# A change to a kernel

A Trainium2 kernel in raw Bass. Each change is traced through the code before it is run; then its result is given, and at the end why.

## The inputs

From the reference program:

~~~python
D_MODEL = 1024
BATCH = 1
SEQ = 512
DEPTH = 2
DEC_BATCH = 1
DEC_SEQ = 64
PAST_LEN = 512
CHUNK = 64
Q_BLOCK = 128
EPS = 1e-6
D_RNN = D_MODEL
LRU_BLOCKS = 16
LRU_BLOCK_W = D_RNN // LRU_BLOCKS
CONV_W = 4
LRU_C = 8.0
N_HEADS = 16
NOPE_DIM = 64
ROPE_DIM = 32
QK_DIM = NOPE_DIM + ROPE_DIM
V_DIM = D_MODEL // N_HEADS
Q_LORA = 384
KV_LORA = 256
ROPE_BASE = 10000.0
N_MEM = 256
MEM_HEADS = 4
MEM_HEAD_DIM = D_MODEL // MEM_HEADS
D_FF = 2816
N_EXPERTS = 8
TOP_K = 2
EXPERT_FF = 1024
N_DENSE = (DEPTH + 1) // 2
N_MOE = DEPTH // 2
SPLIT_POINTS = (D_RNN, 2 * D_RNN, 2 * D_RNN + Q_LORA, 2 * D_RNN + Q_LORA + KV_LORA,
                2 * D_RNN + Q_LORA + KV_LORA + ROPE_DIM, 2 * D_RNN + Q_LORA + KV_LORA + ROPE_DIM + D_MODEL)
IN_COLS = 2 * D_RNN + Q_LORA + KV_LORA + ROPE_DIM + 2 * D_MODEL
kernel_name = 'hybrid_rglru_mla_stream_step'
~~~

The reference program's inputs, by name, type and shape:

~~~text
x_prompt: float32 [1, 512, 1024]
x_sample: float32 [1, 64, 1024]
cache_ckv: float32 [2, 1, 512, 256]
cache_krope: float32 [2, 1, 512, 32]
cache_mem_k: float32 [2, 1, 256, 4, 256]
cache_mem_v: float32 [2, 1, 256, 4, 256]
state_lru: float32 [2, 1, 1024]
state_conv: float32 [2, 1, 3, 1024]
mem_prompt: float32 [1, 256, 1024]
norm_mix: float32 [2, 1024]
w_in: float32 [2, 1024, 4768]
conv_w: float32 [2, 4, 1024]
conv_b: float32 [2, 1024]
lru_wa: float32 [2, 16, 64, 64]
lru_ba: float32 [2, 1024]
lru_wi: float32 [2, 16, 64, 64]
lru_bi: float32 [2, 1024]
lru_lambda: float32 [2, 1024]
q_lat_norm: float32 [2, 384]
w_uq: float32 [2, 384, 1536]
kv_lat_norm: float32 [2, 256]
w_uk: float32 [2, 256, 1024]
w_uv: float32 [2, 256, 1024]
q_head_norm: float32 [2, 96]
k_head_norm: float32 [2, 96]
w_out: float32 [2, 1024, 1024]
norm_mem: float32 [2, 1024]
mem_in_norm: float32 [2, 1024]
w_mq: float32 [2, 1024, 1024]
w_mk: float32 [2, 1024, 1024]
w_mv: float32 [2, 1024, 1024]
w_mo: float32 [2, 1024, 1024]
mq_head_norm: float32 [2, 256]
mk_head_norm: float32 [2, 256]
norm_ffn: float32 [2, 1024]
ffn_w1: float32 [1, 1024, 2816]
ffn_w3: float32 [1, 1024, 2816]
ffn_w2: float32 [1, 2816, 1024]
moe_router: float32 [1, 1024, 8]
moe_router_b: float32 [1, 8]
moe_w1: float32 [1, 8, 1024, 1024]
moe_w3: float32 [1, 8, 1024, 1024]
moe_w2: float32 [1, 8, 1024, 1024]
~~~

## The kernel

This version passes the check below. Parts that the changes do not touch are left out, as marked.

~~~python
from contextlib import ExitStack
import concourse.bass as bass
from concourse import mybir
F32 = mybir.dt.float32
F32R = mybir.dt.float32r
I32 = mybir.dt.int32
U32 = mybir.dt.uint32
ALU = mybir.AluOpType
ACT = mybir.ActivationFunctionType
AX_X = mybir.AxisListType.X
P = 128
D = 1024
C = D // P
# ... lines 14 to 26 left out
BLOCKS = 16
RING = 6
SPLITS = 3
LATE = BLOCKS - 2
# ... lines 31 to 67 left out
    def n(self):
        return self.at()
    def slot(self, ring):
        assert self.i is None or self.per % ring == 0, (self.per, ring)
        return (self.k - 1) % ring
    def use(self, ring, each):
        v = ((self.k - 1) // ring + 1) * each
        return v if self.i is None else self.i * (self.per // ring * each) + v
PER = {
    ('mix', 'pe'): dict(unit=4, acc=8, xc_lo=1, tp=8),
    ('att', 'pe'): dict(q_lo=4, acc=18, v_lo=2, tp=40, p01=4, q_sq=4, p23=4, ka=2, unit=2),
    ('out', 'pe'): dict(unit=2, acc=4),
    ('mem', 'pe'): dict(unit=6, acc=16, mk=2, mc_in=2, tp=12, mq_sq=4, mq_lo=2, pm=2, pms=2),
    ('dense', 'pe'): dict(unit=12, acc=24, hidden=4),
    ('mix', 'act'): dict(acc=8, unit=4, xc=1, g_z=1, tp=8, g_gelu=1, lru_w=1),
    ('att', 'act'): dict(acc=18, s_max=8, tp=40, unit=2, mix_sum=2, v_lo=2),
    ('out', 'act'): dict(acc=4, unit=2),
    ('mem', 'act'): dict(unit=6, acc=16, mc_in=2, tp=12, s_max=4, mem_place=2),
    ('dense', 'act'): dict(acc=24, unit=12, f_hid=4),
    ('mix', 'dve'): dict(acc=8, dve_step=14, unit=4, bd_hi=1, xc_hi=1, g_sq=1, g_th=1, gatt=1, tp=8, lru_t=2, lru_a=2, lru_sqrt=1, grec=1),
    ('att', 'dve'): dict(acc=18, dve_step=84, p_exp=8, tp=40, k_sum=2, q_sq=4, q_hi=4, tp_hi=28, unit=2, mix_hi=2),
    ('out', 'dve'): dict(acc=4, unit=2, x_hi=4, x_sq=4, sq_sum=4),
    ('mem', 'dve'): dict(unit=6, acc=16, mem_place=2, mk_sq=4, dve_step=48, vm_hi=4, mq_hi=4, tp=12, tp_hi=10, p_exp=4, acc_hi=4),
    ('dense', 'dve'): dict(acc=24, unit=12, f_th=4, dve_step=4, f_hi=4, hidden=4),
}
def expert_units():
    up = lambda b: [(b, w, pair) for pair in range(4) for w in ("moe_w1", "moe_w3")]
    down = lambda b: [(b, "moe_w2", pair) for pair in range(4)]
# ... lines 96 to 104 stand in the diff
    return sum(raw_place(k) == raw_place(n) for k in range(n)) + 1
def raw_before(n):
    return max((k for k in range(n) if raw_place(k) == raw_place(n)), default=None)
# ... lines 108 to 114 stand in the diff
    return ap.rearrange("p (c n) -> p c n", n=UW)
def stream_step_kernel(nc, ins, outs):
    ctx = ExitStack()
    with ctx:
        top = [(nc.sbuf_base + 31) // 32 * 32]
        def at(name, shape, dt, offset):
            return nc.alloc_sbuf_tensor_at(name, shape, dt, offset=offset)
        def nbytes(shape):
            n = 4
            for k in shape[1:]:
                n *= k
            return (n + 31) // 32 * 32
        def fixed(name, shape, dt=F32):
            t = at(name, shape, dt, top[0])
            top[0] += nbytes(shape)
            return t
        X = fixed("X", [P, C, T])
        RAW0 = top[0]
        RAW = fixed("RAW", [P, 2, UNIT])
        WH = fixed("WH", [P, 2, UNIT], F32R)
        WL = fixed("WL", [P, 2, UNIT], F32R)
        VF = lambda kt, n, r=P: RAW[0:r, kt // 6, UA + kt % 6 * P:UA + (kt % 6 + n) * P]
        PT = fixed("PT", [P, C, DEPTH * ROWS])
        ident = fixed("ident", [P, P])
        ones = fixed("ones", [P, P])
        MK = fixed("MK", [1, 2 * P], F32R)
        SQ = fixed("SQ", [P, T])
        SQT = fixed("SQT", [P, T])
# ... lines 143 to 147 left out
        LAM = fixed("LAM", [P, C, 8])
# ... lines 149 to 161 left out
            def put(name, shape, dt=F32):
                t = at(name, shape, dt, o[0])
                o[0] += nbytes(shape)
                assert o[0] <= end, (name, o[0], end)
                ends[name] = o[0]
                return t
            return put
        put = region(A0, B0)
        XH, XL = put("XH", [P, C, T], F32R), put("XL", [P, C, T], F32R)
        put = region(B0, W0)
        YH, YL = put("YH", [P, C, T], F32R), put("YL", [P, C, T], F32R)
        put = region(B0, W0)
        REC, TGA = put("REC", [P, C, T]), put("TGA", [P, C, T])
        put = region(B0, W0)
        TOK = put("TOK", [P, TT, D])
        put = region(W0)
        PST = put("PST", [DEPTH * ROWS, D])
        put = region(W0)
# ... lines 180 to 190 left out
        put = region(W0)
# ... lines 192 to 198 left out
        put = region(A0, B0)
# ... lines 200 to 202 left out
        put = region(rest)
# ... lines 204 to 209 left out
        put = region(A0, B0)
# ... lines 211 to 216 left out
        put = region(W0)
        MTH, MTL = put("MTH", [P, C, N_MEM], F32R), put("MTL", [P, C, N_MEM], F32R)
        GMK = put("GMK", [P, MEM_D])
        QF = put("QF", [P, 2, T])
        PM = at("PM", [P, 4, N_MEM], F32, ends["GMK"])
        VMH, VML = put("VMH", [P, 2, 2, MEM_D], F32R), put("VML", [P, 2, 2, MEM_D], F32R)
        KMH, KML = put("KMH", [P, 2, 2, N_MEM], F32R), put("KML", [P, 2, 2, N_MEM], F32R)
        QMH, QML = put("QMH", [P, 2, T], F32R), put("QML", [P, 2, T], F32R)
        MEM = at("MEM", [P, 2, D], F32, ends["QML"])
        MC = at("MC", [P, 2, 2, MEM_D], F32, ends["QML"])
        MF = at("MF", [P, 2, MEM_D], F32, ends["QML"] + nbytes([P, 4, MEM_D]))
        MV = at("MV", [P, 2, MEM_D], F32, ends["QML"] + nbytes([P, 6, MEM_D]))
        PMH, PML = put("PMH", [P, 2, T], F32R), put("PML", [P, 2, T], F32R)
        put = region(W0)
        H1 = put("H1", [P, 2, T])
        TH = put("TH", [P, 2, T])
        GR = put("GR", [P, T])
        SO = [put("SO0", [8, D])]
        put = region(A0, B0)
        XG = put("XG", [P, C, T])
        put = region(A0, B0)
        WH3, WL3 = put("WH3", [P, UNIT], F32R), put("WL3", [P, UNIT], F32R)
        SELT = [put("SELT0", [P, T], F32R)]
        put = region(W0)
        XN_AT = W0
        XN = put("XN", [P, TT, D])
        LT = put("LT", [P, P])
        XB_AT = ends["LT"]
        XB = put("XB", [P, 2, D])
# ... lines 246 to 253 stand in the diff
        RB = put("RB", [P, EXPERTS])
        IOT = put("IOT", [P, P])
        LG = put("LG", [P, 6, TT, EXPERTS])
        LI = put("LI", [P, TT, EXPERTS], U32)
        MR = put("MR", [P, TT + 1, EXPERTS])
        RANK = put("RANK", [P, TT + 1, EXPERTS])
        FAR = put("FAR", [P, TT, EXPERTS])
        CM = put("CM", [P, EXPERTS, EXPERTS])
        NB = put("NB", [P, 4, EXPERTS])
        EB = put("EB", [P, EXPERTS])
        EBI = put("EBI", [P, EXPERTS], I32)
        PS = put("PS", [P, TOP_K, TT])
        PSI = put("PSI", [P, TOP_K, TT], I32)
        PSB = put("PSB", [P, 2, TOP_K, TT])
        GA = put("GA", [P, 4, TT])
        GB = put("GB", [P, 2, TT])
        GM = put("GM", [P, 2, TOP_K, TT])
        put = region(B0 + nbytes([P, TT, D]), W0)
        XT_AT = B0 + nbytes([P, TT, D])
        XTH, XTL = put("XTH", [P, C, P], F32R), put("XTL", [P, C, P], F32R)
        YB = put("YB", [P, 2, D])
        FINAL = [(at("YH0", [P, D], F32R, XB_AT), at("YL0", [P, D], F32R, XB_AT + 4 * D)),
                 (at("YH1", [P, D], F32R, XT_AT), at("YL1", [P, D], F32R, XT_AT + 4 * D))]
        SPLIT = [(WH[:, 0], WL[:, 0]), (WH[:, 1], WL[:, 1]), (WH3[:], WL3[:])]
        XL_AT = B0 - 2 * 4 * UNIT
        RING_AT = [XL_AT, XL_AT + 4 * UNIT, RAW0, RAW0 + 4 * UNIT, XN_AT, XN_AT + 4 * UNIT]
        MW = [at("MW%d" % k, [P, 2, D], F32, offset) for k, offset in enumerate(RING_AT)]
        XS = nc.dram_tensor("dispatched", [BLOCKS * P, D], F32)
        YS = nc.dram_tensor("returned", [BLOCKS * P, D], F32)
        ACC = ctx.enter_context(nc.psum_tensor("ACC", [P, 2, 2, 512], F32))
        TP = ctx.enter_context(nc.psum_tensor("TP", [P, 4, 512], F32))
# ... lines 285 to 303 left out
        def _(pe):
# ... lines 305 to 313 left out
            def open_tp():
                m = t.next("tp")
                pe.wait_ge(s["tp_free"], m.n)
                return TP[:, m.slot(4)]
# ... lines 318 to 364 left out
            for layer in range(DEPTH):
# ... lines 366 to 379 left out
                for n in (UW, UW, LAT - 2 * UW):
                    wh, wl = (unit3(w) for w in weights())
                    for pair in ((0, 1), (2, 3), (4,)):
                        bank = open_acc()
                        for h, tt in enumerate(pair):
# ... lines 385 to 416 left out
                def keys_and_values(wkv):
                    for tiles in ((0, 1, 2, 3), (5, 6, 7, 8), (4,)):
                        bank = open_acc()
                        for k, kt in enumerate(tiles):
# ... lines 421 to 454 left out
                def turn_probabilities(blocks):
                    bank = open_tp()
                    for k, src in enumerate(blocks):
# ... lines 458 to 473 left out
                def attend(head, w, first=False, last=False):
                    following = not (last and head == 1)
# ... lines 476 to 492 left out
                    if following:
# ... lines 494 to 496 left out
                    if following:
# ... lines 498 to 511 left out
                    if head == 1 and following:
# ... lines 513 to 520 left out
                for i in t.loop(3, **PER["att", "pe"]):
                    for pair in range(2):
# ... lines 523 to 533 left out
                for pair in range(4):
                    bank = open_tp()
                    for c in range(2):
                        for mt in range(2):
                            mm = nc.tensor.transpose(bank[:, (c * 2 + mt) * P:(c * 2 + mt + 1) * P],
                                                     MEM[:, mt, (pair * 2 + c) * P:(pair * 2 + c + 1) * P], ident[:, :])
                    mm.then_inc(s["tp_ready"], 1)
                pe.wait_ge(s["tp_free"], t.last("tp", 4))
                for i in t.loop(2, **PER["mem", "pe"]):
                    for head in range(2):
# ... lines 544 to 592 left out
                        for mt, turn in enumerate((nc.tensor.matmul, nc.tensor.transpose)):
# ... lines 594 to 596 left out
                        for dc in range(2):
                            bank = open_acc()
                            for which, (b, cols, n) in enumerate(((0, slice(0, SEQ), SEQ), (1, slice(SEQ, T), NEW))):
# ... lines 600 to 610 left out
                def ffn_piece(tiles):
                    for pair in range(tiles // 2):
# ... lines 613 to 627 left out
                else:
# ... lines 629 to 649 left out
                        mm.then_inc(s["acc_ready"], 1)
                    bank = open_tp()
                    pe.wait_ge(s["chosen"], 1)
                    marks = MR[:].rearrange("p t e -> p (t e)")
                    nc.tensor.matmul(bank[:, 0:(TT + 1) * EXPERTS], LT[:, :], marks, start=True, stop=False)
                    for back in range(1, TT + 1):
                        mm = nc.tensor.matmul(bank[:, back * EXPERTS:(TT + 1) * EXPERTS], ones[:, :], marks[:, 0:(TT + 1 - back) * EXPERTS],
                                              start=False, stop=back == TT)
                    mm.then_inc(s["tp_ready"], 1)
                    pe.wait_ge(s["acc_free"], t.last("acc", 2))
                    pe.wait_ge(s["outc"], layer + 1)
                    bank = open_acc()
                    for c in range(C):
                        mm = nc.tensor.transpose(bank[0:8, c // 4, (c % 4) * P:(c % 4 + 1) * P], OUTC[:, c, :], ident[:, :])
                    mm.then_inc(s["acc_ready"], 1)
                    for tt in range(TT):
                        bank = open_acc()
                        for c in range(C):
                            mm = nc.tensor.transpose(bank[0:rows(tt), c // 4, (c % 4) * P:(c % 4 + 1) * P],
                                                     X[:, c, tt * P:tt * P + rows(tt)], ident[:, :])
                        mm.then_inc(s["acc_ready"], 1)
                    pe.wait_ge(s["acc_free"], t.last("acc", 2))
                    pe.wait_ge(s["tp_free"], t.last("tp", 4))
                    for j in range(2):
                        pe.wait_ge(s["sel"], j + 1)
                        bank = open_acc()
                        for tt in range(TT):
                            n = rows(tt)
# ... lines 678 to 691 stand in the diff
                        wh, wl = (w.rearrange("p (j h n) -> p j h n", j=2, h=2) for w in SPLIT[n % SPLITS])
                        for j in range(2):
                            for h in range(2):
                                c = 2 * pair + j
                                mm = product(out[:, h, :], (lhs[0][:, c, :], lhs[1][:, c, :]), (wh[:, j, h, :], wl[:, j, h, :]),
                                             c == 0, c == last)
                        mm.then_inc(s["m_used"], 1)
                    def expert_up(b):
                        pe.wait_ge(s["m_xt"], b + 1)
                        if b:
                            pe.wait_ge(s["m_gated"], b)
                        for key in ups(b):
# ... lines 704 to 713 stand in the diff
                            pe.wait_ge(s["m_y"], b)
                        down_piece(b, range(4))
                    def turn_block(src):
                        for c in range(C):
                            mm = nc.tensor.transpose(TP[:, c // 4, (c % 4) * P:(c % 4 + 1) * P], src[:, c * P:(c + 1) * P], ident[:, :])
                        return mm
                    def turn_input(b):
                        pe.wait_ge(s["xb%d" % (b % 2)], 16 * (b // 2 + 1))
                        if b >= 2:
                            pe.wait_ge(s["m_gt"], b - 1)
                        turn_block(XB[:, b % 2, :]).then_inc(s["m_xb"], 1)
                    def turn_hidden(b):
                        pe.wait_ge(s["m_gated"], b + 1)
                        pe.wait_ge(s["m_xt"], min(b + 2, BLOCKS))
                        turn_block(HG).then_inc(s["m_gb"], 1)
                    def back_to_tokens(j):
                        high, low = FINAL[j]
                        for tt in range(TT):
                            n = j * TT + tt
                            if n >= 2:
                                pe.wait_ge(s["c_free"], n - 1)
                            for h in range(2):
                                out, mine = ACC[0:rows(tt), n % 2, h, :], SELT[j][:, tt * P:tt * P + rows(tt)]
                                nc.tensor.matmul(out, mine, high[:, h * 512:(h + 1) * 512], start=True, stop=False)
                                mm = nc.tensor.matmul(out, mine, low[:, h * 512:(h + 1) * 512], start=False, stop=True)
                            mm.then_inc(s["c_done"], 1)
                    turn_input(0)
                    for b in range(BLOCKS):
                        expert_up(b)
                        if b + 1 < BLOCKS:
# ... lines 744 to 747 left out
                    pe.wait_ge(s["m_gt"], BLOCKS)
                    pe.wait_ge(s["m_y"], BLOCKS - 1)
                    down_piece(BLOCKS - 1, (0, 1))
                    back_to_tokens(0)
                    down_piece(BLOCKS - 1, (2, 3))
                    pe.wait_ge(s["m_y"], BLOCKS)
                    back_to_tokens(1)
        @block.scalar
        def _(act):
            t = Tally(act)
            fn = nc.scalar.activation
            def split_high(n=UNIT):
# ... lines 760 to 762 left out
                fn(WH[:, k, 0:n], RAW[:, k, 0:n], ACT.Copy).then_inc(s["w_hi"], 1)
# ... lines 764 to 770 left out
            def prepare(m, c, row, to=XH):
                emptied(m)
                fn(row_of(to, c), row_of(X, c), ACT.Copy, scale=gain_of(c, row)).then_inc(s["x_hi"], 1)
                fn(SQT[:], row_of(X, c), ACT.Square).then_inc(s["x_sq"], 1)
            def turned(parts):
                m = t.next("tp")
                act.wait_ge(s["tp_ready"], m.n)
                todo = parts(TP[:, m.slot(4)])
                for k, (out, src, *gain) in enumerate(todo):
                    ins_ = fn(out, src, ACT.Copy, **({"scale": gain[0]} if gain else {}))
                    if k == len(todo) - 1:
                        ins_.then_inc(s["tp_hi"], 1)
            def turned_acc(parts):
# ... lines 784 to 786 left out
                for k, (out, src, *gain) in enumerate(todo):
                    ins_ = fn(out, src, ACT.Copy, **({"scale": gain[0]} if gain else {}))
                    if k == len(todo) - 1:
                        ins_.then_inc(s["acc_hi"], 1)
            def output_projection(row, to=XH):
                for i in t.loop(2, **PER["out", "act"]):
                    for u in range(2):
                        for f, m in enumerate(unit_tiles()):
# ... lines 795 to 803 left out
            for layer in range(DEPTH):
# ... lines 805 to 811 left out
                for i in t.loop(C // 2, **PER["mix", "act"]):
                    unit_tiles()
                    fn(BDH[:], BD[:, :, bass.ds(i * 2, 2), :], ACT.Copy).then_inc(s["bd_hi"], 1)
                    act.wait_ge(s["xc"], t.next("xc").n)
                    fn(XCH[:], XC[:], ACT.Copy).then_inc(s["xc_hi"], 1)
# ... lines 817 to 821 left out
                    pair = TGA[:, bass.ds(i * 2, 2), :]
                    fn(pair, pair, ACT.Tanh, scale=0.5).then_inc(s["gatt"], 1)
                    for f in range(2):
                        for gate, dst in enumerate((TR, TI)):
                            for h in range(2):
                                m = t.next("tp")
                                act.wait_ge(s["tp_ready"], m.n)
                                fn(dst[:, f, h * (CONV // 2):(h + 1) * (CONV // 2)], TP[:, m.slot(4), 0:CONV // 2], ACT.Tanh,
# ... lines 830 to 832 left out
                    for f in range(2):
                        sp, neg = (LAM[:, bass.ds(i * 2 + f, 1), j] for j in (0, 3))
                        fn(LU[:, f, :], TR[:, f, :], ACT.Tanh, bias=sp, scale=sp).then_inc(s["lru_t"], 1)
# ... lines 836 to 853 left out
                def values_high(first):
                    if not first:
                        act.wait_ge(s["tp_ready"], t.last("tp"))
                    fn(key_tiles(VH, 0, 6), VF(0, 6), ACT.Copy)
                    fn(key_tiles(VH, 6, 3), VF(6, 3), ACT.Copy).then_inc(s["v_hi"], 1)
                def keys_out(first=False):
                    if not first:
                        act.wait_ge(s["v_lo"], t.next("v_lo").n)
                    for n, kt in enumerate((0, 5, 4)):
# ... lines 863 to 867 left out
                        if kt == 4:
                            fn(VF(4, 1, NEW), bank[0:NEW, 0, P:2 * P], ACT.Copy)
                            fn(key_tiles(KF, 4, 1, NEW), bank[0:NEW, 0, 0:P], ACT.Copy).then_inc(s["acc_free"], 1)
                        else:
                            kv = bank.rearrange("p h (t n) -> p (h t) n", n=UW)
                            if kt == 0:
                                fn(VF(0, 4).rearrange("p (t n) -> p t n", n=P), kv[:, :, P:UW], ACT.Copy)
                            else:
                                fn(VF(5, 1), kv[:, 0, P:UW], ACT.Copy)
                                fn(VF(6, 3).rearrange("p (t n) -> p t n", n=P), kv[:, 1:4, P:UW], ACT.Copy)
                            fn(KF[:, kt:kt + 4].rearrange("p t a b -> p t (a b)"), kv[:, :, 0:P], ACT.Copy).then_inc(s["acc_free"], 1)
                    act.wait_ge(s["acc_free"], m.at(2))
                    fn(KA[:, :, :, 0:NOPE], KF[:], ACT.Square).then_inc(s["k_sq"], 1)
                def queries_high():
# ... lines 882 to 886 left out
                    fn(QTH[:], SQ[:], ACT.Copy).then_inc(s["q_hi"], 1)
# ... lines 888 to 900 left out
                def mixed_high(tile):
                    act.wait_ge(s["mix_sum"], t.next("mix_sum").n)
                    fn(YH[:, bass.ds(tile, 1), :], AO[:].rearrange("p (a b) -> p a b", a=1), ACT.Copy, scale=0.25)\
                        .then_inc(s["mix_hi"], 1)
                def attend(head, tile=None, first=False, last=False, split=UA):
                    following = not (last and head == 1)
# ... lines 907 to 913 left out
                    if following:
# ... lines 915 to 919 left out
                    if following:
# ... lines 921 to 929 left out
                    if head == 1 and following:
# ... lines 931 to 941 left out
                for i in t.loop(3, **PER["att", "act"]):
                    for pair in range(2):
                        attend(1)
                        attend(0, tile=i * 2 + pair)
# ... lines 946 to 962 left out
                for i in t.loop(2, **PER["mem", "act"]):
                    for head in range(2):
# ... lines 965 to 975 left out
                        fn(VMH[:, 0], MV[:], ACT.Copy).then_inc(s["vm_hi"], 1)
                        act.wait_ge(s["mc_in"], t.next("mc_in").at(0, 32))
                        fn(VMH[:, 1], MC[:, :, 1, :], ACT.Copy).then_inc(s["vm_hi"], 1)
                        for dc in range(2):
                            emptied(t.next("acc"))
                            fn((SQ, SQT)[dc][:], QF[:, dc, :], ACT.Square).then_inc(s["mq_sq"], 1)
                            fn(QMH[:, dc, :], QF[:, dc, :], ACT.Copy, scale=PT[:, dc, base + R_MQ:base + R_MQ + 1])\
# ... lines 983 to 1004 left out
                def hidden_tiles(tiles):
                    for pair in range(tiles // 2):
# ... lines 1007 to 1009 left out
                        act.wait_ge(s["f_hid"], t.next("f_hid").n)
                        fn(YH[:, 2 * pair:2 * pair + 2, :], H1[:], ACT.Copy).then_inc(s["f_hi"], 1)
                if layer == 0:
                    for i in t.loop(2, **PER["dense", "act"]):
                        hidden_tiles(8)
                        for k in range(4):
                            unit_tiles()
                    hidden_tiles(6)
                    for k in range(4):
                        for f, m in enumerate(unit_tiles()):
                            prepare(m, 2 * k + f, ROWS + R_MIX)
                    t.skip("acc", 1)
                else:
                    t.skip("tp", 3)
                    act.wait_ge(s["rt"], 1)
                    for tt in range(TT):
                        m = t.next("acc")
                        act.wait_ge(s["acc_ready"], m.n)
                        r = rows(tt)
                        fn(XN[0:r, tt, :].rearrange("p (a n) -> p a n", a=2), ACC[0:r, m.slot(2)], ACT.Copy, scale=rt[0:r, tt:tt + 1])\
                            .then_inc(s["acc_free"], 1)
                        act.wait_ge(s["acc_free"], m.at(2))
                        act.sem_inc(s["xn"], 1)
                    act.wait_ge(s["lg_diff"], 1)
                    fn(GA[:, 2, :], GA[:, 2, :], ACT.Exp).then_inc(s["lg_exp"], 1)
                    pairs = lambda two_banks: two_banks.rearrange("p a n -> p (a n)")
                    def halve(keys):
                        for key in keys:
# ... lines 1038 to 1044 stand in the diff
                        fn(XTH[:].rearrange("p c n -> p (c n)"), pairs(TP[:, 0:2]), ACT.Copy).then_inc(s["m_xh"], 1)
                    def gate_tanh(b):
                        act.wait_ge(s["m_used"], PLACE[b, "moe_w3", 3] + 1)
                        if b:
                            act.wait_ge(s["m_gated"], b)
                        fn(HT[:], pairs(ACC[:, 0]), ACT.Tanh, scale=0.5).then_inc(s["m_th"], 1)
                    def hidden_turned(b):
# ... lines 1052 to 1059 stand in the diff
                            fn(FINAL[b - LATE][0][:], pairs(TP[:, 2:4]), ACT.Copy).then_inc(s["m_yh"], 1)
                        else:
                            if b >= 2:
                                act.wait_ge(s["ys%d" % (b % 2)], 16 * (b // 2))
                            fn(YB[:, b % 2, :], pairs(TP[:, 2:4]), ACT.Copy).then_inc(s["m_y"], 1)
                    act.wait_ge(s["acc_free"], t.last("acc", 2))
                    halve(ups(0)[0:3])
                    t.skip("acc", 1 + TT)
                    for j in range(2):
                        m = t.next("acc")
                        act.wait_ge(s["acc_ready"], m.n)
                        fn(SELT[j][:], pairs(ACC[:, m.slot(2)])[:, 0:T], ACT.Copy).then_inc(s["acc_free"], 1)
                        act.wait_ge(s["acc_free"], m.at(2))
                    input_turned(0)
                    for b in range(BLOCKS):
# ... lines 1075 to 1081 stand in the diff
                            halve(following(b))
                            block_out(b - 1)
                        hidden_turned(b)
                    block_out(BLOCKS - 1)
        @block.vector
        def _(dve):
            t = Tally(dve)
            v = nc.vector
            def step(ins_):
                ins_.then_inc(s["dve_step"], 1)
                dve.wait_ge(s["dve_step"], t.next("dve_step").n)
            def split_low(n=UNIT):
                m = t.next("unit")
                k = m.slot(2)
                dve.wait_ge(s["w_hi"], m.n)
                v.tensor_tensor(WL[:, k, 0:n], RAW[:, k, 0:n], WH[:, k, 0:n].bitcast(F32), ALU.subtract).then_inc(s["w_lo"], 1)
            def take_acc():
                m = t.next("acc")
                dve.wait_ge(s["acc_ready"], m.n)
                return ACC[:, m.slot(2)], m
            def take_tp():
                m = t.next("tp")
                dve.wait_ge(s["tp_ready"], m.n)
                return TP[:, m.slot(4)], m
            def turned(parts):
                bank, m = take_tp()
                dve.wait_ge(s["tp_hi"], t.next("tp_hi").n)
                lows(parts(bank)).then_inc(s["tp_free"], 1)
            def turned_acc(parts):
                bank, m = take_acc()
                dve.wait_ge(s["acc_hi"], t.next("acc_hi").n)
                lows(parts(bank)).then_inc(s["acc_free"], 1)
            def lows(todo):
                for out, src, high, *gain in todo:
# ... lines 1116 to 1195 left out
            for layer in range(DEPTH):
# ... lines 1197 to 1224 left out
                for i in t.loop(C // 2, **PER["mix", "dve"]):
                    pair = bass.ds(i * 2, 2)
# ... lines 1227 to 1235 left out
                    v.tensor_copy(HBT[:], HB[:, pair, :])
                    dve.wait_ge(s["bd_hi"], t.next("bd_hi").n)
                    v.tensor_tensor(BDL[:], BD[:, :, pair, :], BDH[:].bitcast(F32), ALU.subtract)
                    dve.wait_ge(s["acc_free"], m.at(2))
                    v.tensor_copy(OUTC[:, pair, 0:3], XP[:, :, SEQ:SEQ + 3])
                    v.tensor_copy(OUTC[:, pair, 4:7], XP[:, :, T + 3:T + 6])
# ... lines 1242 to 1294 left out
                    v.tensor_copy(OUTC[:, pair, 3:4], TI[:, :, SEQ - 1:SEQ])
                    v.tensor_copy(OUTC[:, pair, 7:8], TI[:, :, T + 2:T + 3])
# ... lines 1297 to 1299 left out
                    step(v.scalar_tensor_tensor(out=REC[:, pair, :], in0=XP[:, :, 3:3 + T], scalar=1.0, in1=G[:], op0=ALU.add, op1=ALU.mult))
                v.memset(RPT[NEW:P, 4], 0.0)
                w_region_free()
                for n, width in enumerate((UW, UW, LAT - 2 * UW)):
                    for k, pair in enumerate(((0, 1), (2, 3), (4,))):
                        bank, m = take_acc()
                        for h, tt in enumerate(pair):
# ... lines 1307 to 1401 left out
                def attend(head, tile=None, first=False, last=False, split=UA):
                    following = not (last and head == 1)
# ... lines 1404 to 1425 left out
                    if head == 1 and following:
# ... lines 1427 to 1434 left out
                    if following:
# ... lines 1436 to 1440 left out
                    if following:
# ... lines 1442 to 1450 left out
                    if following:
                        query_scales()
                    if head == 1 and following:
# ... lines 1454 to 1464 left out
                for i in t.loop(3, **PER["att", "dve"]):
                    for pair in range(2):
                        attend(1)
                        attend(0, tile=i * 2 + pair)
# ... lines 1469 to 1554 left out
                def hidden_tiles(tiles):
                    for pair in range(tiles // 2):
# ... lines 1557 to 1571 left out
                        v.tensor_tensor(YL[:, 2 * pair:2 * pair + 2, :], H1[:], YH[:, 2 * pair:2 * pair + 2, :].bitcast(F32), ALU.subtract)\
# ... lines 1573 to 1594 left out
                else:
# ... lines 1596 to 1676 left out
                        if j:
                            dve.wait_ge(s["acc_ready"], t.last("acc"))
                        for tt in range(TT):
                            ins_ = v.tensor_scalar(SEL[:, tt, :], IOT[:], PSB[:, j, 0, tt:tt + 1], None, ALU.is_equal)
                        step(ins_)
                        for tt in range(TT):
                            ins_ = v.scalar_tensor_tensor(out=SEL[:, tt, :], in0=IOT[:], scalar=PSB[:, j, 1, tt:tt + 1], in1=SEL[:, tt, :],
                                                          op0=ALU.is_equal, op1=ALU.add)
                        ins_.then_inc(s["sel"], 1)
                        t.skip("acc", 1)
                    pairs = lambda two_banks: two_banks.rearrange("p a n -> p (a n)")
                    def halve_low(keys):
                        for key in keys:
                            k = TURN[key]
                            dve.wait_ge(s["m_hi"], k + 1)
                            high, low = SPLIT[k % SPLITS]
                            v.tensor_tensor(low, MW[raw_place(PLACE[key])][:].rearrange("p j n -> p (j n)"), high.bitcast(F32), ALU.subtract)\
                                .then_inc(s["m_lo"], 1)
                    def input_low(b):
                        dve.wait_ge(s["m_xh"], b + 1)
                        v.tensor_tensor(XTL[:].rearrange("p c n -> p (c n)"), pairs(TP[:, 0:2]),
                                        XTH[:].rearrange("p c n -> p (c n)").bitcast(F32), ALU.subtract).then_inc(s["m_xt"], 1)
                    def gated(b):
                        dve.wait_ge(s["m_th"], b + 1)
                        step(v.scalar_tensor_tensor(out=HT[:], in0=HT[:], scalar=1.0, in1=pairs(ACC[:, 0]), op0=ALU.add, op1=ALU.mult))
                        if b:
                            dve.wait_ge(s["m_gb"], b)
                        v.scalar_tensor_tensor(out=HG[:], in0=HT[:], scalar=0.5, in1=pairs(ACC[:, 1]), op0=ALU.mult, op1=ALU.mult)\
# ... lines 1705 to 1711 stand in the diff
                        dve.wait_ge(s["m_yh"], j + 1)
                        v.tensor_tensor(low[:], pairs(TP[:, 2:4]), high[:].bitcast(F32), ALU.subtract).then_inc(s["m_y"], 1)
                    def add_late(j):
                        for tt in range(TT):
                            n, r = j * TT + tt, rows(tt)
                            dve.wait_ge(s["c_done"], n + 1)
                            v.scalar_tensor_tensor(out=TOK[0:r, tt, :], in0=pairs(ACC[:, n % 2])[0:r], scalar=GB[0:r, j, tt:tt + 1],
                                                   in1=TOK[0:r, tt, :], op0=ALU.mult, op1=ALU.add).then_inc(s["c_free"], 1)
                    halve_low(ups(0)[0:3])
                    input_low(0)
                    for b in range(BLOCKS):
# ... lines 1723 to 1729 stand in the diff
                            halve_low(following(b))
                            if b - 1 >= LATE:
                                out_low(b - 1 - LATE)
                        hidden_low(b)
                    add_late(0)
                    dve.wait_ge(s["c_free"], TT)
                    for k in range(TOP_K):
                        for tt in range(TT):
                            r = rows(tt)
                            dve.wait_ge(s["yg%d" % tt], 16 * (k + 1))
                            v.scalar_tensor_tensor(out=TOK[0:r, tt, :], in0=XN[0:r, tt, :], scalar=GA[0:r, k, tt:tt + 1],
                                                   in1=TOK[0:r, tt, :], op0=ALU.mult, op1=ALU.add).then_inc(s["yg_used"], 1)
                    out_low(1)
                    dve.wait_ge(s["yg_used"], TOP_K * TT)
                    add_late(1)
        @block.gpsimd
        def _(pool):
            t = Tally(pool)
            load = pool.dma_start
            for name, n in (("acc_free", 2), ("tp_free", 4), ("w_lo", 2), ("mem_place", 1)):
                pool.sem_inc(s[name], n)
            nc.gpsimd.memset(ident[:], 0.0).then_inc(s["consts"], 1)
            nc.gpsimd.memset(PST[:], 0.0).then_inc(s["pst"], 1)
            nc.gpsimd.memset(MK[:, P:P + NEW].bitcast(F32), 0.0)
            nc.gpsimd.memset(ones[:], 1.0).then_inc(s["consts"], 1)
            pool.wait_ge(s["consts"], 2)
            nc.gpsimd.affine_select(out=ident[:], in_=ident[:], compare_op=ALU.not_equal, fill=1.0, base=0, pattern=[[-1, P]],
                                    channel_multiplier=1).then_inc(s["consts"], 1)
            nc.gpsimd.memset(MK[:, 0:NEW].bitcast(F32), 1.0)
            nc.gpsimd.memset(MK[:, NEW:P].bitcast(F32), 0.0)
            nc.gpsimd.memset(MK[:, P + NEW:2 * P].bitcast(F32), MASKED).then_inc(s["consts"], 1)
            pool.wait_ge(s["pst"], 1)
            n = 0
            for layer in range(DEPTH):
                r = layer * ROWS
# ... lines 1765 to 1783 left out
            for layer in range(DEPTH):
# ... lines 1785 to 1789 left out
                for gate, name in enumerate(("lru_wa", "lru_wi")):
# ... lines 1791 to 1793 left out
                if layer == 0:
                    nc.gpsimd.memset(ZT[:], 0.0).then_inc(s["zeros"], 1)
                    pool.wait_ge(s["zeros"], 1)
                    for k in range(BLOCKS // 4):
                        load(XS[k * 4 * P:(k + 1) * 4 * P, :].rearrange("(p t) (a n) -> p (t a) n", p=P, n=256),
                             ZT[:, :].unsqueeze(1).to_broadcast([P, 16, 256])).then_inc(s["cleared"], 16)
                    load(YS[LATE * P:BLOCKS * P, :].rearrange("(p t) (a n) -> p (t a) n", p=P, n=256),
                         ZT[:, :].unsqueeze(1).to_broadcast([P, 8, 256])).then_inc(s["cleared"], 16)
                    pool.wait_ge(s["cleared"], 16 * (BLOCKS // 4 + 1))
# ... lines 1803 to 1890 left out
            for b in range(BLOCKS):
                if b + 2 < BLOCKS:
# ... lines 1893 to 1897 left out
            pool.wait_ge(s["m_lo"], TURN[LATE, "moe_w2", 1] + 1)
# ... lines 1899 to 1909 left out
        def _(sp):
            t = Tally(sp)
            def unit(*pieces):
                m = t.next("unit")
                k = m.slot(2)
                sp.wait_ge(s["w_lo"], m.n)
                for dst, src in pieces:
                    sp.dma_start(dst(RAW[:, k]), src).then_inc(s["landed%d" % k], LANDED // len(pieces))
# ... lines 1918 to 1923 left out
            for layer in range(DEPTH):
# ... lines 1925 to 1928 left out
                for k, n in enumerate((UW, UW, LAT - 2 * UW)):
                    columns(w_in, 2 * D + k * UW, n)
                for i in t.loop(4, unit=2):
                    for group in range(2):
# ... lines 1933 to 1937 left out
                        sp.wait_ge(s["w_lo"], m.n)
                        heads = [bass.ds(i * 4 + group * 2 + h, 1) for h in range(2)]
                        for h in range(2):
                            sp.dma_start(q(RAW[:, k])[:, :, h:h + 1, 0:QK], uq[:, :, heads[h], :]).then_inc(s["landed%d" % k], 16)
                        for h in range(2):
                            sp.dma_start(q(RAW[:, k])[:, :, h:h + 1, QK:P], uq[:, :, heads[h], NOPE:QK]).then_inc(s["landed%d" % k], 16)
                        for j, name in enumerate(("w_uk", "w_uv")):
                            sp.dma_start(kv(RAW[:, k])[:, :, j * P:(j + 1) * P],
                                         rows_of(ins[name][layer])[:, :, bass.ds(i * 256 + group * P, P)]).then_inc(s["landed%d" % k], 16)
                sp.wait_ge(s["v_lo"], 8 * (layer + 1))
# ... lines 1948 to 1953 left out
                            columns(ins[name][layer], i * 512 + head * UW)
                for i in t.loop(2, unit=2):
                    for u in range(2):
                        columns(ins["w_mo"][layer], i * 512 + u * UW)
                def ffn(w1, w3, w2, at0, tiles):
                    for pair in range(tiles // 2):
                        columns(w1, at0 + pair * UW)
                        columns(w3, at0 + pair * UW)
                    for k in range(4):
                        columns(w2, k * UW, tiles=tiles)
                if layer == 0:
                    w1, w3, w2 = (ins[n][0] for n in ("ffn_w1", "ffn_w3", "ffn_w2"))
                    for i in t.loop(2, unit=12):
                        ffn(w1, w3, w2[bass.ds(i * 1024, 1024), :], i * 1024, 8)
                    ffn(w1, w3, w2[2048:D_FF, :], 2048, 6)
            m = t.next("unit")
            sp.wait_ge(s["w_lo"], m.n)
            sp.sem_inc(s["landed%d" % m.slot(2)], LANDED)
            expert = {b: b for b in range(EXPERTS)}
            for n, (b, w, pair) in enumerate(UNITS):
                if n == 0:
                    sp.wait_ge(s["x_low_free"], DEPTH)
                if n == 2:
                    sp.wait_ge(s["w_lo"], m.at(2))
                if n == 4:
                    sp.wait_ge(s["disp"], 16 * TOP_K * TT)
                    sp.wait_ge(s["eb"], 1)
                if b not in expert:
# ... lines 1982 to 1991 stand in the diff
                sp.wait_ge(s["c_free"], TT + tt + 1)
                dst = outs["y_prompt"][0, tt * P:(tt + 1) * P, :] if tt < 4 else outs["y_sample"][0]
                sp.dma_start(dst, TOK[0:rows(tt), tt, :]).then_inc(s["y_out"], 16)
            sp.wait_ge(s["y_out"], 16 * TT)
_INS = ['x_prompt', 'x_sample', 'cache_ckv', 'cache_krope', 'cache_mem_k', 'cache_mem_v', 'state_lru', 'state_conv',
        'mem_prompt', 'norm_mix', 'w_in', 'conv_w', 'conv_b', 'lru_wa', 'lru_ba', 'lru_wi', 'lru_bi', 'lru_lambda',
        'q_lat_norm', 'w_uq', 'kv_lat_norm', 'w_uk', 'w_uv', 'q_head_norm', 'k_head_norm', 'w_out',
        'norm_mem', 'mem_in_norm', 'w_mq', 'w_mk', 'w_mv', 'w_mo', 'mq_head_norm', 'mk_head_norm',
        'norm_ffn', 'ffn_w1', 'ffn_w3', 'ffn_w2', 'moe_router', 'moe_router_b', 'moe_w1', 'moe_w3', 'moe_w2']
_OUTS = [('y_prompt', (1, 512, 1024)), ('y_sample', (1, 64, 1024)), ('new_ckv_p', (2, 1, 512, 256)),
         ('new_krope_p', (2, 1, 512, 32)), ('new_lru_p', (2, 1, 1024)), ('new_conv_p', (2, 1, 3, 1024)),
         ('new_mem_k_p', (2, 1, 256, 4, 256)), ('new_mem_v_p', (2, 1, 256, 4, 256)),
         ('new_ckv_s', (2, 1, 64, 256)), ('new_krope_s', (2, 1, 64, 32)), ('new_lru_s', (2, 1, 1024)),
         ('new_conv_s', (2, 1, 3, 1024))]
def rope_tables():
    import numpy as _np
    half = 16
    inv_freq = (_np.float32(10000.0) ** (-_np.arange(half, dtype=_np.float32) / _np.float32(half))).astype(_np.float32)
    ang = _np.arange(576, dtype=_np.float32)[None, :] * inv_freq[:, None]
    cos, sin = _np.cos(ang), _np.sin(ang)
    tok = _np.stack([_np.concatenate([cos, cos]), _np.concatenate([-sin, sin])]).transpose(2, 0, 1)
    rows = _np.concatenate([_np.ones((64, 576)), cos, cos, sin, -sin])
    return _np.ascontiguousarray(tok, _np.float32), _np.ascontiguousarray(rows, _np.float32)
def kernel(**inputs):
    import numpy as _np
    import concourse.bacc as _bacc
    from concourse import mybir as _mybir
    from concourse.bass_utils import run_bass_kernel_spmd as _run
# ... lines 2020 to 2033 left out
~~~

## The check

Each version is built for the chip and then run in the instruction-level simulator with its race detector on. The run must end, and the outputs must be finite and agree with the reference within bounds. A version can fail by a data race, a semaphore race, a deadlock, NaN or inf, wrong values, a read of memory that it has not written, or a refusal by the build. The simulator fills memory that was never written with NaN and refuses most reads of bytes that still belong to an earlier tile.

## Change 1, to the kernel above

~~~diff
--- before.py
+++ after.py
@@ -96,9 +96,7 @@
     return up(0) + [u for b in range(1, BLOCKS) for u in up(b) + down(b - 1)] + down(BLOCKS - 1)
 UNITS = expert_units()
 PLACE = {u: n for n, u in enumerate(UNITS)}
-WHOLE = ("moe_w2", 3)
-HALVED = [u for u in UNITS if u[1:] != WHOLE]
-TURN = {u: n for n, u in enumerate(HALVED)}
+TURN = PLACE
 def raw_place(n):
     return n % RING if n < len(UNITS) - RING else n % RING % 4
 def raw_turn(n):
@@ -108,7 +106,7 @@
 def ups(b):
     return [(b, w, pair) for pair in range(4) for w in ("moe_w1", "moe_w3")]
 def downs(b):
-    return [(b, "moe_w2", pair) for pair in range(3)]
+    return [(b, "moe_w2", pair) for pair in range(4)]
 def following(b):
     return ups(b + 1)[0:3] if b + 1 < BLOCKS else downs(b)
 def unit3(ap):
@@ -246,8 +244,7 @@
         HT_AT = ends["XB"]
         HT, HG = put("HT", [P, D]), put("HG", [P, D])
         SEL = at("SEL", [P, TT, P], F32, HT_AT)
-        GTH, GTL = put("GTH", [P, 6, P], F32R), put("GTL", [P, 6, P], F32R)
-        GT = put("GT", [P, 2, P])
+        GTH, GTL = put("GTH", [P, C, P], F32R), put("GTL", [P, C, P], F32R)
         SO.append(put("SO1", [8, D]))
         SELT.append(put("SELT1", [P, T], F32R))
         RW = put("RW", [P, C, EXPERTS])
@@ -678,14 +675,6 @@
                             mm = nc.tensor.transpose(bank[:, tt // 4, (tt % 4) * P:(tt % 4) * P + n], SEL[0:n, tt, :], ident[0:n, 0:n])
                         mm.then_inc(s["acc_ready"], 1)
                     pe.wait_ge(s["acc_free"], t.last("acc", 2))
-                    def whole_unit(key, out, lhs):
-                        n = PLACE[key]
-                        pe.wait_ge(s["mw%d" % raw_place(n)], 16 * raw_turn(n))
-                        for j in range(2):
-                            for h in range(2):
-                                mm = nc.tensor.matmul(out[:, h, :], lhs[:, j, :], MW[raw_place(n)][:, j, h * 512:(h + 1) * 512],
-                                                      start=False, stop=j == 1)
-                        mm.then_inc(s["m_used"], 1)
                     def halved_unit(key, out, lhs, last):
                         n, pair = TURN[key], key[2]
                         pe.wait_ge(s["m_lo"], n + 1)
@@ -704,10 +693,7 @@
                             halved_unit(key, ACC[:, int(key[1] == "moe_w3")], (XTH, XTL), C - 1)
                     def down_piece(b, pairs):
                         for pair in pairs:
-                            if pair == 3:
-                                whole_unit((b, "moe_w2", 3), TP[:, 2:4], GT)
-                            else:
-                                halved_unit((b, "moe_w2", pair), TP[:, 2:4], (GTH, GTL), None)
+                            halved_unit((b, "moe_w2", pair), TP[:, 2:4], (GTH, GTL), C - 1)
                     def expert_down(b):
                         pe.wait_ge(s["m_gt"], b + 1)
                         if b:
@@ -1038,7 +1024,7 @@
                             n, k = PLACE[key], TURN[key]
                             act.wait_ge(s["mw%d" % raw_place(n)], 16 * raw_turn(n))
                             if k >= SPLITS:
-                                act.wait_ge(s["m_used"], PLACE[HALVED[k - SPLITS]] + 1)
+                                act.wait_ge(s["m_used"], k - SPLITS + 1)
                             fn(SPLIT[k % SPLITS][0], MW[raw_place(n)][:].rearrange("p j n -> p (j n)"), ACT.Copy).then_inc(s["m_hi"], 1)
                     def input_turned(b):
                         act.wait_ge(s["m_xb"], b + 1)
@@ -1052,8 +1038,7 @@
                         act.wait_ge(s["m_gb"], b + 1)
                         if b:
                             act.wait_ge(s["m_used"], PLACE[b - 1, "moe_w2", 3] + 1)
-                        fn(GT[:].rearrange("p c n -> p (c n)"), TP[:, 1, 2 * P:4 * P], ACT.Copy)
-                        fn(GTH[:].rearrange("p c n -> p (c n)"), pairs(TP[:, 0:2])[:, 0:6 * P], ACT.Copy).then_inc(s["m_gh"], 1)
+                        fn(GTH[:].rearrange("p c n -> p (c n)"), pairs(TP[:, 0:2]), ACT.Copy).then_inc(s["m_gh"], 1)
                     def block_out(b):
                         act.wait_ge(s["m_used"], PLACE[b, "moe_w2", 3] + 1)
                         if b >= LATE:
@@ -1075,7 +1060,7 @@
                         halve(ups(b)[3:8])
                         halve(downs(b - 1)[0:2] if b else following(b)[0:2])
                         gate_tanh(b)
-                        halve(downs(b - 1)[2:3] if b else following(b)[2:3])
+                        halve(downs(b - 1)[2:4] if b else following(b)[2:3])
                         if b + 1 < BLOCKS:
                             input_turned(b + 1)
                         if b:
@@ -1705,7 +1690,7 @@
                             .then_inc(s["m_gated"], 1)
                     def hidden_low(b):
                         dve.wait_ge(s["m_gh"], b + 1)
-                        v.tensor_tensor(GTL[:].rearrange("p c n -> p (c n)"), pairs(TP[:, 0:2])[:, 0:6 * P],
+                        v.tensor_tensor(GTL[:].rearrange("p c n -> p (c n)"), pairs(TP[:, 0:2]),
                                         GTH[:].rearrange("p c n -> p (c n)").bitcast(F32), ALU.subtract).then_inc(s["m_gt"], 1)
                     def out_low(j):
                         high, low = FINAL[j]
@@ -1723,7 +1708,7 @@
                         halve_low(ups(b)[3:8])
                         halve_low(downs(b - 1)[0:2] if b else following(b)[0:2])
                         gated(b)
-                        halve_low(downs(b - 1)[2:3] if b else following(b)[2:3])
+                        halve_low(downs(b - 1)[2:4] if b else following(b)[2:3])
                         if b + 1 < BLOCKS:
                             input_low(b + 1)
                         if b:
@@ -1982,10 +1967,7 @@
                     expert[b] = sp.value_load(EBI[0:1, b - EXPERTS:b - EXPERTS + 1], min_val=0, max_val=EXPERTS - 1)
                 before = raw_before(n)
                 if before is not None:
-                    if UNITS[before] in TURN:
-                        sp.wait_ge(s["m_lo"], TURN[UNITS[before]] + 1)
-                    else:
-                        sp.wait_ge(s["m_used"], before + 1)
+                    sp.wait_ge(s["m_lo"], before + 1)
                 rows_ = ins[w][0, bass.ds(expert[b], 1)].rearrange("o (c p) n -> p (o c) n", p=P)
                 sp.dma_start(MW[raw_place(n)][:], rows_[:, 2 * pair:2 * pair + 2, :]).then_inc(s["mw%d" % raw_place(n)], 16)
             for tt in range(TT):
~~~

### Trace

1. Hunks in order.
- Globals: `WHOLE` and `HALVED` go, and `TURN = PLACE`. All 192 units (16 blocks × 12) are now split through `SPLIT[k % 3]`.
- `downs(b)` has 4 units instead of 3, which changes `following(15)`.
- `GTH`, `GTL` grow from 6 to 8 tiles and `GT` goes.
- PE: `whole_unit` goes. `down_piece` uses `halved_unit(..., C - 1)` for pair 3, with a wait on `m_lo` and output `TP[:, 2:4]`.
- ACT `halve`: the slot wait becomes `m_used >= k - SPLITS + 1`.
- ACT `hidden_turned` and DVE `hidden_low` cover all of `TP[:, 0:2]`.
- ACT and DVE loops: `downs(b - 1)[2:4]`.
- SP: the ring wait is always `m_lo >= before + 1`.

2. Numbering. `up(0)` takes 0..7. For b ≥ 1, `up(b)` starts at B = 8 + 12(b − 1), and `down(b − 1)` takes B+8..B+11. For b = 15, B = 176, so `down(14)` is 184..187 and `down(15)` is 188..191.

Do ACT and DVE halve in this order, so that `m_hi` and `m_lo` count places?
- Prologue: 0..2.
- b = 0: `ups[3:8]` 3..7, `following[0:2]` 8, 9, `following[2:3]` 10.
- b = 1 (B = 8): 11..15, then 16, 17, then 18, 19, then `following(1)` 20..22.
- b = 8 (B = 92): 95..99, 100..103, 104..106.
- b = 15: 179..183, 184..187, `following(15) = downs(15)` 188..191.

The sequence has no gap, and both engines run the same list.

3. Slot reuse. Every unit increments `m_used` once on PE in place order. Slot k % 3 was last read by unit k − 3, whose completion makes `m_used` equal k − 2, which is the new wait. DVE's `low` write follows `m_hi >= k + 1`, so it is ordered after the same reader.

4. Middle trips: can `halve(B+11)` stall? It needs PE unit B+8, which is `expert_down(b − 1)` pair 0. That waits on `m_gt >= b` and `m_y >= b − 1`, both given in trip b − 1. The order of PE's loop is in lines 744 to 747, which are left out.

If `turn_input(b + 1)` precedes `expert_down(b − 1)`, it needs `xb` and `m_gt >= b`. The `xb` load conditions are left out. `m_xb`'s consumer `input_turned(b + 1)` comes later on ACT, but PE does not wait for it before the down units. `halve(following(b))` needs B+9..B+11, which are down units whose lows are already issued. No printed wait in these trips points forward.

5. Last trip, ACT and DVE, with real numbers. Inside `if b:` ACT runs `halve(following(15))`, then `block_out(14)`, and after that `hidden_turned(15)`. The halves wait as follows:
- k = 188: `m_used >= 186`, unit 185, `down(14)` pair 1.
- k = 189: `m_used >= 187`, unit 186.
- k = 190: `m_used >= 188`, unit 187, the last of `down(14)`.
- k = 191: `m_used >= 189`, unit 188, which is `down(15)` pair 0.

In the old code `downs(15)` had three units, matching the three slots, and each waited only on earlier blocks. The fourth one now waits on a unit of its own block.

6. What precedes unit 188 on PE? The printed tail is `pe.wait_ge(s["m_gt"], BLOCKS)`, `pe.wait_ge(s["m_y"], BLOCKS - 1)`, `down_piece(BLOCKS - 1, (0, 1))`.
- `m_gt` is incremented only in `hidden_low(b)`, so 16 needs `hidden_low(15)`.
- `hidden_low(15)` waits `m_gh >= 16`, which comes from `hidden_turned(15)` on ACT.
- `hidden_turned(15)` stands after `halve(following(15))` in ACT's stream, behind the wait `m_used >= 189`.

The cycle is ACT `halve(191)` → PE unit 188 → `m_gt >= 16` → DVE `hidden_low(15)` → ACT `hidden_turned(15)` → ACT `halve(191)`. Each link is an explicit wait placed ahead in its engine's own instruction stream, so timing cannot break it.

7. A second loop closes the same way. `m_y >= 15` needs `out_low(0)` on DVE, since block 14 = `LATE`. That waits `m_yh >= 1` from `block_out(14)`, which also stands behind `halve(191)`. DVE itself sits in `halve_low(following(15))` on `m_hi >= 192`, ahead of `out_low(0)` and `hidden_low(15)`. `m_used` stops at 188, `m_hi` and `m_lo` at 191, and `m_gt` at 15.

8. SP ring. `MW[raw_place(n)]` is read by ACT's Copy and DVE's subtract, and `m_lo >= before + 1` follows both because DVE waits `m_hi` first. For n = 6, before is 0 and the wait is 1. The last six units use `n % 6 % 4`:
- 186 → 0, 187 → 1, 188 → 2, 189 → 3.
- 190 → 0 with before 186, needing `m_lo >= 187`.
- 191 → 1 with before 187, needing `m_lo >= 188`.

Both counts are reached before the stall, so all loads complete and SP is not part of the cycle. The removed `m_used` wait and PE's `mw` wait belonged to the direct read of `MW`, which PE no longer makes.

9. Space. The old tiles took 3072 + 3072 + 1024 = 7168 bytes per partition, and the new take 4096 + 4096 = 8192, a growth of 1024 bytes. The region's end is in left-out lines, so the total cannot be formed.

10. `GTH` and `GTL`. ACT writes 1024 columns from TP banks 0 and 1 after `m_gb >= b + 1` and `m_used >= PLACE[b − 1, "moe_w2", 3] + 1`, which follows the last reader of both tiles. DVE reads the same banks only after `m_gh`, so the two engines do not meet in a bank. The subtract has one PSUM input. Pair 3 reads c = 6 and 7, both written by these instructions before `m_gt`. The accumulation starts at c = 0 and stops at c = 7 into banks 2 and 3.

11. The pool line `m_lo >= TURN[LATE, "moe_w2", 1] + 1` now evaluates to 186. It names the same unit as before and is reachable ahead of the stall.

12. Weighing. Numbering, slot reuse, the weight ring and the enlarged tiles close on printed waits, and the riskiest of these, the `SPLIT` overwrite, is closed by `m_used >= k - SPLITS + 1`. The build could only object to 1 KiB of growth, which the printed lines do not show to overflow. The cycle of steps 5 to 7 holds on every schedule in block 15. The forecast is a deadlock, with ACT waiting for `m_used >= 189` and PE for `m_gt >= 16`.

Verdict before the run: it deadlocks (chance of passing: 2 in 100).

### Result

The version deadlocked.

~~~text
DeadlockException: Deadlock detected!
simulate(): machine quiescent with 15 timeline(s) still parked — deadlock:
  Core 0: PE waits for DVE, DVE waits for ACT, ACT waits for PE.
  Core 0: PE is stuck at I-19529 (EventSemaphore, just before kernel.py:304): m_gt (Sem144) is 15 and must be >= 16. DVE I-29741 (TensorTensor, kernel.py:1693) would add 1, but comes 2 instructions after I-29737, where DVE is stuc
~~~

## Trying a fix

Steps 5 to 7 found it: PE parked at `m_gt` 15, needing 16, and DVE parked before I-29741 (the message is cut there) are that cycle. Unit 191 must be halved after `hidden_turned(15)` on ACT and `hidden_low(15)` on DVE, still ahead of `block_out(15)` and `add_late(0)`.

~~~diff
--- before.py
+++ after.py
@@ -109,5 +109,5 @@
     return [(b, "moe_w2", pair) for pair in range(4)]
 def following(b):
-    return ups(b + 1)[0:3] if b + 1 < BLOCKS else downs(b)
+    return ups(b + 1)[0:3] if b + 1 < BLOCKS else downs(b)[0:3]
 def unit3(ap):
     return ap.rearrange("p (c n) -> p c n", n=UW)
@@ -1068,4 +1068,5 @@
                             block_out(b - 1)
                         hidden_turned(b)
+                    halve(downs(BLOCKS - 1)[3:4])
                     block_out(BLOCKS - 1)
         @block.vector
@@ -1717,4 +1718,5 @@
                                 out_low(b - 1 - LATE)
                         hidden_low(b)
+                    halve_low(downs(BLOCKS - 1)[3:4])
                     add_late(0)
                     dve.wait_ge(s["c_free"], TT)
~~~

Units 188 to 190 now wait only for `down(14)`, so `hidden_low(15)` brings `m_gt` to 16. PE then runs unit 188, `m_used` reaches 189, and ACT and DVE split unit 191 before PE asks for `m_lo` 192. The order of places stays unbroken, and `add_late(0)` needs only the earlier `back_to_tokens(0)`. What remains is a fault in the tail that the stall hid, such as a race over reused space; the printed waits show none. Chance of passing: 92 in 100.

The patched version passed the check.

The run confirms that splitting unit 191 after the loop removes the deadlock; the patched version was not run on a chip. It cures the fault with every wait kept and all 192 units split. It gives up splitting unit 191 before `hidden_turned(15)`. The cause's "ahead of" `add_late(0)` is too strict: on the printed waits `out_low(1)` sets the limit on DVE.

## Why change 1 failed

With `SPLITS = 3`, `halve` of unit k waits for PE's unit k − 3, so a `downs` list split ahead of `hidden_turned` of its own block may hold at most three units. The original `downs(15)` had three, which kept every slot wait on block 14.

A chip would hang too (not run): the waits are explicit, and the Trainium skill, "Debugging Trainium Hangs", names unsatisfiable semaphore waits as a cause of hangs.

The trace in hindsight. Steps 5 and 6 decided it, and they hold. The second loop of step 7 is gone in the patched version, where `block_out(14)` and `out_low(0)` precede the fourth split. Steps 3 and 4 rested on PE's left-out loop order, step 4 also on the left-out `xb` loads, and step 9 on the unprinted region end. The runs settle these for the simulator: the build accepted the extra 1024 bytes, and the middle trips did not stall. Of the stopping values in step 7, the message as printed confirms only that of `m_gt`.

To carry over. When a change lengthens a list of units that is prepared ahead through a ring of slots, run by hand every kind of trip that prepares it, the last included: if the list outgrows the ring (four units, three slots), at least one slot wait lands on a consumer of the same list. Check whether that consumer's other inputs depend, directly or through another engine, on anything later in the waiting engine's own stream.
